# A change to a kernel

A Trainium2 kernel in Tile. Each change is traced through the code before it is run; then its result is given, and at the end why.

## The inputs

From the reference program:

~~~python
D_MODEL = 1024
BATCH = 1
SEQ = 256
DEPTH = 1
GRID_W = 64
NA_HEADS = 8
NA_HEAD_DIM = 64
NA_WIN_ROWS_MAX = 8
NA_WIN_COLS = 16
NA_WIDTH = NA_HEADS * NA_HEAD_DIM
MLA_HEADS = 8
MLA_Q_RANK = 256
MLA_KV_RANK = 128
MLA_NOPE_DIM = 64
MLA_ROPE_DIM = 32
MLA_V_DIM = 64
MLA_QK_DIM = MLA_NOPE_DIM + MLA_ROPE_DIM
MLA_WIDTH = MLA_HEADS * MLA_V_DIM
ROPE_THETA = 10000.0
ATTN_BLOCK = 128
IN_SPLITS = (NA_WIDTH, NA_WIDTH, NA_WIDTH, MLA_Q_RANK, MLA_KV_RANK, MLA_ROPE_DIM, D_MODEL, D_MODEL)
IN_COLS = 3 * NA_WIDTH + MLA_Q_RANK + MLA_KV_RANK + MLA_ROPE_DIM + 2 * D_MODEL
N_EXPERTS = 64
TOP_K = 8
N_GROUPS = 8
TOPK_GROUPS = 4
EXPERT_FF = 256
SHARED_FF = 256
ROUTED_SCALE = 2.5
MOE_CHUNK = 128
EPS = 1e-6
NEG_BIG = -1e30
kernel_name = "hybrid_na_mla_moe_encoder_block"
_drawn_inputs = setup_inputs
def setup_inputs(seed: int = 0) -> dict:
    key = jax.random.key(seed)
    ks = iter(jax.random.split(key, 32))
    f32 = jnp.float32
    nrm = lambda shape, s: jax.random.normal(next(ks), shape, f32) * s
    gain = lambda shape: 1.0 + 0.05 * jax.random.normal(next(ks), shape, f32)
    L, D, E, F = DEPTH, D_MODEL, N_EXPERTS, EXPERT_FF
    x = jax.random.normal(next(ks), (BATCH, SEQ, D), f32)
    c = jax.random.normal(next(ks), (BATCH, D), f32)
    positions = jnp.broadcast_to(jnp.arange(SEQ, dtype=jnp.int32)[None, :], (BATCH, SEQ))
    return {
        "x": x,
        "c": c,
        "positions": positions,
        "w_ada": nrm((L, D, 6 * D), 0.3 * D ** -0.5),
        "b_ada": nrm((L, 6 * D), 0.02),
        "g_norm1": gain((L, D)),
        "w_in": nrm((L, D, IN_COLS), D ** -0.5),
        "g_na_q": gain((L, NA_HEAD_DIM)),
        "g_na_k": gain((L, NA_HEAD_DIM)),
        "na_rpb": nrm((L, NA_HEADS, 2 * NA_WIN_ROWS_MAX - 1, 2 * NA_WIN_COLS - 1), 0.1),
        "g_q_lat": gain((L, MLA_Q_RANK)),
        "w_uq": nrm((L, MLA_Q_RANK, MLA_HEADS * MLA_QK_DIM), MLA_Q_RANK ** -0.5),
        "g_kv_lat": gain((L, MLA_KV_RANK)),
        "w_ukv": nrm((L, MLA_KV_RANK, MLA_HEADS * (MLA_NOPE_DIM + MLA_V_DIM)), MLA_KV_RANK ** -0.5),
        "g_mla_q": gain((L, MLA_QK_DIM)),
        "g_mla_k": gain((L, MLA_QK_DIM)),
        "w_proj_na": nrm((L, NA_WIDTH, D), NA_WIDTH ** -0.5),
        "w_proj_mla": nrm((L, MLA_WIDTH, D), MLA_WIDTH ** -0.5),
        "w_out": nrm((L, D, D), D ** -0.5),
        "g_norm2": gain((L, D)),
        "w_router": nrm((L, D, E), D ** -0.5),
        "e_bias": nrm((L, E), 0.01),
        "w_exp_gate": nrm((L, E, D, F), D ** -0.5),
        "w_exp_up": nrm((L, E, D, F), D ** -0.5),
        "w_exp_down": nrm((L, E, F, D), F ** -0.5),
        "w_sh_gate": nrm((L, D, SHARED_FF), D ** -0.5),
        "w_sh_up": nrm((L, D, SHARED_FF), D ** -0.5),
        "w_sh_down": nrm((L, SHARED_FF, D), SHARED_FF ** -0.5),
    }
def setup_inputs(seed=0):
    import zlib
    import numpy as np
    out = dict(_drawn_inputs(seed))
    spreads = {}
    factors = {'g_norm1': 8.0,
     'g_na_q': 8.0,
     'g_na_k': 8.0,
     'na_rpb': 8.0,
     'g_q_lat': 8.0,
     'w_uq': 3.877,
     'g_kv_lat': 8.0,
     'g_mla_q': 8.0,
     'g_mla_k': 8.0,
     'g_norm2': 3.712,
     'e_bias': 3.882}
    for name, (base, spread) in spreads.items():
        noise = np.random.default_rng([zlib.crc32(name.encode()), seed]).standard_normal(out[name].shape)
        drawn = base * np.exp(spread * noise) if base else spread * noise
        out[name] = __import__('jax').numpy.asarray(drawn.astype(out[name].dtype))
    for name, factor in factors.items():
        out[name] = (out[name] * factor).astype(out[name].dtype)
    return out
~~~

## The kernel

This version passes the check below. Parts that the changes do not touch are left out, as marked.

~~~python
import math
from contextlib import ExitStack
import numpy as np
import concourse.bass as bass
import concourse.tile as tile
from concourse import mybir
from concourse.masks import make_identity
from concourse._compat import with_exitstack
F32 = mybir.dt.float32
F32R = mybir.dt.float32r
BF = mybir.dt.bfloat16
I32 = mybir.dt.int32
AF = mybir.ActivationFunctionType
ALU = mybir.AluOpType
AX = mybir.AxisListType
ENG = mybir.EngineType
P = 128
S = 256
D = 1024
NT = 2
KD = D // P
H = 8
DH = 64
QR = 256
KVR = 128
ROPE = 32
QK = 96
E = 64
TOPK = 8
NG = 8
FF = 256
EPS = 1e-6
NEG = -1e30
CAP = 64
IN_COLS = 4000
@with_exitstack
def kernel_body(ctx, tc, x, c, positions, w_ada, b_ada, g_norm1, w_in, g_na_q, g_na_k,
                             na_rpb, g_q_lat, w_uq, g_kv_lat, w_ukv, g_mla_q, g_mla_k, w_proj_na,
                             w_proj_mla, w_out, g_norm2, w_router, e_bias, w_exp_gate, w_exp_up,
                             w_exp_down, w_sh_gate, w_sh_up, w_sh_down, out, dbg=None):
    nc = tc.nc
    ctx.enter_context(tc.manual_schedule())
    V, A, G, T, Y = nc.vector, nc.scalar, nc.gpsimd, nc.tensor, nc.sync
    def dump(name, ap):
        if dbg is not None and name in dbg:
            G.dma_start(dbg[name], ap)
    big = ctx.enter_context(tc.tile_pool(name="big", bufs=1))
    cst = ctx.enter_context(tc.tile_pool(name="cst", bufs=1))
    pst = ctx.enter_context(tc.tile_pool(name="pst", bufs=1, space=bass.MemoryType.PSUM))
    Sl = [big.tile([P, 4096], F32, name=f"S{i}") for i in range(5)]
    Dl = [big.tile([P, 2048], F32, name=f"D{i}") for i in range(4)]
    bias_t = big.tile([P, 3072], F32, name="bias_t")
    Dl.append(bias_t[:, 1024:])
    X = big.tile([P, NT, D], F32, name="X")
    gate2 = big.tile([P, D], F32, name="gate2")
    shb = big.tile([P, 4], F32, name="shb")
    B = [pst.tile([P, 512], F32, name=f"B{i}") for i in range(8)]
    class Ring:
        def __init__(self, tiles):
            self.t = tiles
            self.i = -1
        def __call__(self):
            self.i += 1
            return self.t[self.i % len(self.t)]
    def v3(t, a):
        return t.rearrange("p (a b) -> p a b", a=a)
    def flat(t):
        return t.rearrange("p a b -> p (a b)")
    def mm3(p, a, b, first, last):
        T.matmul(p, a[0], b[0], start=first, stop=False)
        T.matmul(p, a[0], b[1], start=False, stop=False)
        T.matmul(p, a[1], b[0], start=False, stop=last)
# ... lines 73 to 77 left out
    p1 = p1_stack.enter_context(tc.tile_pool(name="p1", bufs=1))
    Rh = p1.tile([P, 2, KD, S], F32R, name="Rh")
    Ry = p1.tile([P, 2, 2048], F32R, name="Ry")
    Rw = [p1.tile([P, 2, 2048], F32R, name=f"Rw{i}") for i in range(2)]
# ... lines 82 to 85 left out
    xn = v3(gates[0].rearrange("p k n -> p (k n)"), NT)
    bias = bias_t.rearrange("p (h m c) -> p h m c", h=H, m=6)
    gate1 = bias_t[:, :D]
    qk = Sl[0][:, :2048].rearrange("p (s t n) -> p s t n", s=2, t=NT)
    qkT = Sl[0][:, 2048:].rearrange("p (s a n) -> p s a n", s=2, a=4)
# ... lines 91 to 110 left out
    csb = p1.tile([P, KD], F32, name="csb")
# ... lines 112 to 116 left out
    for j in range(2):
        A.dma_start(modr[64 * j:64 * j + 64:32], bass.AP(
            tensor=b_ada.tensor, offset=b_ada.offset + 1024 * j, ap=[[128, 2], [256, 4], [1, 128]]))
    def load_a(i, k2=None):
        s = v3(Sl[i % 3], KD)
        lo, hi = (0, 256) if k2 is None else (128 * k2, 128 * k2 + 128)
        for j in range(2):
            Y.dma_start(s[:, :, 256 * j + lo:256 * j + hi], wada[:, :, 1024 * j + 256 * i + lo:1024 * j + 256 * i + hi])
    def load_w(k):
        d = Dl[k % 4]
        Y.dma_start(d[:, 0:1024], win[:, k, 0:1024])
        Y.dma_start(d[:, 1024:1440], win[:, k, 1536:1952])
    c_cols = (3072, 4096, 2048, 5120)
    def c_load(n):
        if n < 16:
            c0 = c_cols[n // 4] + 256 * (n % 4)
            Y.dma_start(v3(c_t[n], KD), wada[:, :, c0:c0 + 256])
# ... lines 134 to 142 left out
    flip = p1.tile([P, P], F32, name="flip")
    make_identity(nc, flip)
    idg = cst.tile([P, 3 * P], F32R, name="idg")
    V.tensor_copy(idg[:, P:2 * P], flip)
    ident = idg[:, P:2 * P].bitcast(F32)
    nwt = p1.tile([P, 96], F32, name="nwt")
    onec = cst.tile([P, 1], F32, name="onec")
    V.memset(onec, 1.0)
    G2 = cst.tile([P, KD], F32, name="G2")
    sh2 = cst.tile([P, KD], F32, name="sh2")
    rx2 = cst.tile([P, NT], F32, name="rx2")
    nhalf = cst.tile([P, NT], F32, name="nhalf")
    V.memset(nhalf, -0.5)
    onesf = p1.tile([P, P], F32, name="onesf")
    V.memset(onesf, 1.0)
    def rsqrt(dst, ss, cols, *means):
        v, y, t = [nwt[:, j * 32:j * 32 + cols] for j in range(3)]
        for c_, n in means:
            V.tensor_scalar(v[:, c_], ss[:, c_], 1.0 / n, EPS, op0=ALU.mult, op1=ALU.add)
        yi = y.bitcast(I32)
        V.tensor_scalar(yi, v.bitcast(I32), 1, None, op0=ALU.logical_shift_right)
        V.tensor_scalar(yi, yi, -1.0, float(0x5f3759df), op0=ALU.mult, op1=ALU.add)
        for i in range(3):
            V.scalar_tensor_tensor(t, y, -0.5, y, op0=ALU.mult, op1=ALU.mult)
            V.tensor_tensor(t, t, v, op=ALU.mult)
            V.scalar_tensor_tensor(dst if i == 2 else y, t, 1.5, y, op0=ALU.add, op1=ALU.mult)
    ALL = slice(None)
    V.memset(flip, 0.0)
    for z in range(2):
        f_ = flip[64 * z:64 * z + 64, 64 * z:64 * z + 64]
        G.affine_select(f_, f_, pattern=[[1, 64]], compare_op=ALU.not_equal, fill=1.0, base=-63, channel_multiplier=1)
    cmask = p1.tile([P, 64], F32, name="cmask")
    V.memset(cmask, 0.0)
    for z in range(2):
        lo, hi = cmask[64 * z:64 * z + 64, 0:48], cmask[64 * z:64 * z + 64, 16:64]
        G.affine_select(lo, lo, pattern=[[1, 48]], compare_op=ALU.is_ge, fill=NEG, base=-55, channel_multiplier=1)
        G.affine_select(hi, hi, pattern=[[-1, 48]], compare_op=ALU.is_ge, fill=NEG, base=70 - 16, channel_multiplier=-1)
    g1c = p1.tile([P, KD], F32, name="g1c")
    T.transpose(B[6][:, :KD], g1r, ident[:KD, :KD])
    V.tensor_copy(g1c, B[6][:, :KD])
    sc = p1.tile([P, KD, 32], F32, name="sc")
    V.memset(sc, 0.0)
    A.activation(sc[:, :, 0], csb, AF.Silu)
    ss = p1.tile([P, 2], F32, name="ss")
    rx = p1.tile([P, 2], F32, name="rx")
# ... lines 188 to 192 left out
    pos_i = p1.tile([P, NT], I32, name="pos_i")
# ... lines 194 to 200 left out
    gcol = p1.tile([P, 8], F32, name="gcol")
    gq8 = p1.tile([P, 1], F32, name="gq8")
    g_k2, gql, gkv, gmq, gmk = gcol[:, 1:2], gcol[:, 2:4], gcol[:, 4:5], gcol[:, 5:6], gcol[:, 6:7]
    b2c = p1.tile([P, 2, KD], F32, name="b2c")
    g2c = p1.tile([P, KD], F32, name="g2c")
# ... lines 206 to 208 left out
    ang = p1.tile([P, NT, 16], F32, name="ang")
    cosa = p1.tile([P, NT, 16], F32, name="cosa")
    nn = p1.tile([P, NT, 16], F32, name="nn")
    posf = p1.tile([P, NT], F32, name="posf")
    inv = p1.tile([P, 16], F32, name="inv")
# ... lines 214 to 234 left out
    sh1 = p1.tile([P, KD], F32, name="sh1")
    G1 = p1.tile([P, KD], F32, name="G1")
    def ada_first(i, k2=None):
        p = B[6]
        s = v3(Sl[i % 3], KD)
        js = range(4) if k2 is None else (k2, k2 + 2)
        for k in range(KD):
            for j in js:
                T.matmul(p[32 * j:32 * j + 32, 0:128], sc[:, k, :], s[:, k, 128 * j:128 * j + 128],
                         start=(k == 0), stop=(k == KD - 1))
        if k2 is None:
            V.tensor_tensor(modr[:, i], p[:, 0:128], modr[:, i], op=ALU.add)
        else:
            for j in js:
                r_ = slice(32 * j, 32 * j + 32)
                V.tensor_tensor(modr[r_, i], p[r_, 0:128], modr[r_, i], op=ALU.add)
# ... lines 251 to 272 left out
    def w1_split(k):
        d, e = Dl[k % 4][:, :1440], w1_st[(k + 1) % 3]
        A.copy(e[:, 0, :1440], d)
        V.tensor_tensor(e[:, 1, :1440], d, e[:, 0, :1440], op=ALU.subtract)
    LB = (1024, 1152, 1280, 1312)
# ... lines 278 to 293 left out
    NU = 18
    w_st = [Rw[0], Rw[1]] * 7 + [Rw[0], Rw[1], Ry, Rw[0]]
    def load_u(u, eng=Y):
        d = Dl[u % 2]
        if u >= NU:
            return
        if 10 <= u < 14:
            for s in range(2):
# ... lines 302 to 308 left out
    def split_hi(u, z):
        if u < NU:
            z_ = slice(1024 * z, 1024 * z + 1024)
            A.copy(w_st[u][:, 0, z_], Dl[u % 2][:, z_])
    def split_lo(u, z, now=True):
        if u < NU:
            z_ = slice(1024 * z, 1024 * z + 1024)
            V.tensor_tensor(w_st[u][:, 1, z_], Dl[u % 2][:, z_], w_st[u][:, 0, z_], op=ALU.subtract)
            if z and now:
                load_u(u + 2)
    def split_u(u):
        for z in range(2):
            split_hi(u, z)
        for z in range(2):
            split_lo(u, z)
    def w_u(u, n):
        return [v3(w_st[u][:, j], n) for j in range(2)]
    raw_b = [v3(Sl[1][:, 1536 * z:1536 * z + 1024], 4)[:, :, 0:219] for z in range(2)]
    def load_bias(z):
        for rr in range(2):
            Y.dma_start(raw_b[z][64 * rr:64 * rr + 64], bass.AP(
                tensor=na_rpb.tensor, offset=na_rpb.offset + 4 * z * 465 + (5 - rr) * 31 - 48,
                ap=[[1, 64], [465, 4], [1, 219]]))
    def mask_bias(z):
        for m in range(6):
            V.tensor_tensor(bias[:, 4 * z:4 * z + 4, m], raw_b[z][:, :, 31 * m:31 * m + 64],
                            cmask[:, None, :].to_broadcast([P, 4, 64]), op=ALU.add)
    r_mm, r_tr, r_sp = Ring([B[0], B[1], B[2]]), Ring([B[3], B[6]]), Ring([B[4], B[5]])
    def by_quarters(p, cols, w):
        for r in range(2):
            for j in range(4):
                T.matmul(p[32 * j:32 * j + 32], cols[:, 4 * r + j], w(4 * r + j), start=(r == 0), stop=(r == 1))
    def c_half(n):
        w = v3(c_t[n], KD)
        a_ = accs[n // 4 % 2][:, 256 * (n % 4):256 * (n % 4) + 256]
        p = B[6][:, 256:512] if n < 4 else r_tr()[:, :256]
        by_quarters(p, sc, lambda k: w[:, k])
        A.copy(a_, p)
        if n > 1:
            c_load({2: 5, 3: 6, 4: 7, 5: 8, 6: 9, 7: 16}.get(n, n + 2))
    def c_finish(q):
# ... lines 350 to 358 left out
        else:
# ... lines 360 to 363 left out
            if q == 3:
                return dst, ps
            for hf in range(2):
                n_ = slice(hf * 512, hf * 512 + 512)
                V.tensor_copy(dst[:, n_], ps[hf])
    def c_add(q):
        ac = accs[q % 2]
        V.tensor_tensor(ac[0:1], ac[0:1], (gate1, gate2)[q - 2][0:1], op=ALU.add)
    def c_base(q):
        Y.dma_start((gate1, gate2)[q - 2][0:1], b_ada[0:1, c_cols[q]:c_cols[q] + D])
    def warm(n):
        for i in range(n):
            T.matmul(B[5][:, :P], onesf, onesf, start=True, stop=True)
# ... lines 377 to 437 left out
    def v_tile(u):
        p = r_mm()
        w = w_u(u, KD)
        for t in range(NT):
            t_ = slice(t * 128, t * 128 + 128)
            for k in range(KD):
                mm3(p[:, t * 256:t * 256 + 256], (hH[:, k, t_], hL[:, k, t_]), (w[0][:, k], w[1][:, k]),
                    k == 0, k == KD - 1)
        A.copy(vna[:, :, u * 256:u * 256 + 256], v3(p, NT))
# ... lines 447 to 450 left out
    nas = p1.tile([P, 2, NT, H], F32, name="nas")
# ... lines 452 to 477 left out
    lr = p1.tile([P, NT, 2], F32, name="lr")
    rsqrt(lr.rearrange("p t j -> p (t j)"), lsp[:, 0:4], 4, (slice(0, 4, 2), QR), (slice(1, 4, 2), KVR))
    krr = p1.tile([P, NT, 32], F32, name="krr")
    V.tensor_copy(krr, lsp[:, 128:384].rearrange("p (t n) -> p t n", t=NT)[:, :, 96:128])
    def gate_block(b):
        p = r_mm()
        w = w_u(2 + b // 2, KD)
        n_ = slice((b % 2) * 128, (b % 2) * 128 + 128)
        for k in range(KD):
            mm3(p[:, :256], (w[0][:, k, n_], w[1][:, k, n_]), (hH[:, k], hL[:, k]), k == 0, k == KD - 1)
        A.copy(gates[b // 8][:, b % 8], p[:, :256])
    def na_transposes(s, a0):
        p = r_tr()
        for a in (a0, a0 + 1):
            for t in range(NT):
                o = (a - a0) * 256 + t * 128
                T.transpose(p[:, o:o + 128], qk[:, s, t, a * 128:(a + 1) * 128], ident if s else flip)
        dst = qkT[:, s, a0:a0 + 2].rearrange("p a n -> p (a n)")
        if s:
            A.activation(dst, p, AF.Copy, scale=g_k2)
        else:
            V.tensor_scalar(dst, p, gq8, None, op0=ALU.mult)
# ... lines 500 to 509 left out
    def mla_up(t):
        t_ = slice(t * 128, t * 128 + 128)
        for lo, n in ((0, 512), (512, 256)):
            p = r_mm()
            for j in range(2):
                T.matmul(p[:, :n], lat[:, j, t_], uq[:, j * 768 + lo:j * 768 + lo + n], start=(j == 0), stop=(j == 1))
            A.activation(qm[:, t].rearrange("p h n -> p (h n)")[:, lo:lo + n], p[:, :n], AF.Copy, scale=lr[:, t, 0:1])
        for hf in range(2):
            p = r_mm()
            n_ = slice(hf * 512, hf * 512 + 512)
            T.matmul(p, lat[:, 2, t_], ukv[:, n_], start=True, stop=True)
            A.activation(kvm[:, t].rearrange("p h n -> p (h n)")[:, n_], p, AF.Copy, scale=lr[:, t, 1:2])
    kr = p1.tile([P, NT, 32], F32, name="kr")
    ms = p1.tile([P, 2, NT, H], F32, name="ms")
    krs = p1.tile([P, NT], F32, name="krs")
    qsc = p1.tile([P, NT, H], F32, name="qsc")
    def rope(dst1, dst2, x1, x2, cs, sn, a_, b_):
        V.tensor_tensor(a_, x1, sn, op=ALU.mult)
        V.tensor_tensor(b_, x2, sn, op=ALU.mult)
        V.tensor_tensor(dst1, x1, cs, op=ALU.mult)
        V.tensor_tensor(dst2, x2, cs, op=ALU.mult)
        V.tensor_tensor(dst1, dst1, b_, op=ALU.subtract)
        V.tensor_tensor(dst2, dst2, a_, op=ALU.add)
    def mla_rope_k():
        rope(kr[:, :, 0:16], kr[:, :, 16:32], krr[:, :, 0:16], krr[:, :, 16:32], cosa, sina,
             tmp[:, 0, :, 0], tmp[:, 1, :, 0])
        for t in range(NT):
            V.scalar_tensor_tensor(tmp[:, 0, t, 0:2].rearrange("p a b -> p (a b)"), kr[:, t], 1.0, kr[:, t],
                                   op0=ALU.mult, op1=ALU.mult, accum_out=krs[:, t:t + 1])
    def mla_rope_q(t):
        cb = cosa[:, t, None, :].to_broadcast([P, H, 16])
        sb = sina[:, t, None, :].to_broadcast([P, H, 16])
        lo, hi = qm[:, t, :, 64:80], qm[:, t, :, 80:96]
        rope(lo, hi, lo, hi, cb, sb, tmp[:, 0, t], tmp[:, 1, t])
    def mla_squares(t):
        A.activation(scr[t], qm[:, t].rearrange("p h n -> p (h n)"), AF.Square)
        A.activation(scs[t].rearrange("p (h n) -> p h n", h=H), kvm[:, t, :, 0:64], AF.Square)
    def mla_sums(t):
        V.tensor_reduce(ms[:, 0, t], scr[t].rearrange("p (h n) -> p h n", h=H), axis=AX.X, op=ALU.add)
        V.tensor_reduce(ms[:, 1, t], scs[t].rearrange("p (h n) -> p h n", h=H), axis=AX.X, op=ALU.add)
        V.tensor_scalar(ms[:, 1, t], ms[:, 1, t], krs[:, t:t + 1], None, op0=ALU.add)
    def mla_prep3():
        mf = ms.rearrange("p s t h -> p (s t h)")
        rsqrt(mf, mf, 32, (ALL, QK))
        V.tensor_scalar(qsc, ms[:, 0], QK ** -0.5, None, op0=ALU.mult)
    def mla_prep4(t):
        V.tensor_tensor(km[:, t, :, 0:64], kvm[:, t, :, 0:64], ms[:, 1, t, :, None].to_broadcast([P, H, 64]),
                        op=ALU.mult)
        V.tensor_tensor(km[:, t, :, 64:96], kr[:, t, None, :].to_broadcast([P, H, 32]),
                        ms[:, 1, t, :, None].to_broadcast([P, H, 32]), op=ALU.mult)
    def mla_transposes(s, h0):
        src, dst, g_ = ((qm, qmT, gmq), (km, kmT, gmk))[s]
        p = r_tr()
        for h in (h0, h0 + 1):
            for t in range(NT):
                o = (h - h0) * 256 + t * 128
                T.transpose(p[:QK, o:o + 128], src[:, t, h], ident)
        d = dst[:QK, h0:h0 + 2].rearrange("p h n -> p (h n)")
        if s:
            A.activation(d, p[:QK], AF.Copy, scale=g_[:QK])
        else:
            V.tensor_scalar(d, p[:QK], g_[:QK], None, op0=ALU.mult)
    st = {}
    st_mx = p1.tile([P, 4, NT], F32, name="st_mx")
    st_sm = p1.tile([P, 4, NT], F32, name="st_sm")
    def att_s(kind, h):
        sp = r_sp()
        for t in range(NT):
            t_ = slice(t * 128, t * 128 + 128)
            if kind == 0:
                lo = 64 * (h % 2)
                T.matmul(sp[:, t * 256:(t + 1) * 256], qkT[lo:lo + 64, 0, h // 2, t_], qkT[lo:lo + 64, 1, h // 2],
                         start=True, stop=True)
            else:
                T.matmul(sp[:, t * 256:(t + 1) * 256], qmT[:QK, h, t_], kmT[:QK, h], start=True, stop=True)
        pr = r_pr()
        i = len(st) % 4
        mx, sm = st_mx[:, i], st_sm[:, i]
        if kind == 0:
            for t in range(NT):
                m0 = 2 - 2 * t
                V.tensor_tensor_reduce(pr[:, t], sp[:, t * 256:(t + 1) * 256],
                                       bias[:, h, m0:m0 + 4].rearrange("p m c -> p (m c)"), 1.0, -3e38,
                                       ALU.add, ALU.max, mx[:, t:t + 1])
            V.tensor_scalar(mx, mx, -1.0, None, op0=ALU.mult)
        else:
            V.tensor_reduce(mx, v3(sp, NT), axis=AX.X, op=ALU.max)
            V.scalar_tensor_tensor(mx, mx, -1.0, qsc[:, :, h], op0=ALU.mult, op1=ALU.mult)
        for t in range(NT):
            A.activation(pr[:, t], pr[:, t] if kind == 0 else sp[:, t * 256:(t + 1) * 256], AF.Exp,
                         bias=mx[:, t:t + 1], scale=1.0 if kind == 0 else qsc[:, t, h:h + 1], accum_out=sm[:, t:t + 1])
        st[kind, h] = pr, sm
    def att_n(kind, h):
        pr, sm = st[kind, h]
        V.reciprocal(sm, sm)
        for t in range(NT):
            V.tensor_scalar(pr[:, t], pr[:, t], sm[:, t:t + 1], None, op0=ALU.mult)
    def att_t(kind, h):
        pr = st[kind, h][0]
        p = r_tr()
        for kc in range(2):
            for t in range(NT):
                o = kc * 256 + t * 128
                T.transpose(p[:, o:o + 128], pr[:, t, kc * 128:(kc + 1) * 128], ident if kind else flip)
        pT = r_pT()
        A.copy(pT.rearrange("p k n -> p (k n)"), p)
        st[kind, h] = pT
    def att_y(kind, h):
        pT = st[kind, h]
        lo = 64 * (h % 2)
        yp = B[7]
        for kc in range(2):
            v_ = vna[:, kc, h * 64:(h + 1) * 64] if kind == 0 else kvm[:, kc, h, 64:128]
            T.matmul(yp[lo:lo + 64, :256], v_, pT[:, kc], start=(kc == 0), stop=(kc == 1))
        if h % 2:
            A.copy(yH[:, kind, h // 2], yp[:, :256])
            V.tensor_tensor(yL[:, kind, h // 2], yp[:, :256], yH[:, kind, h // 2], op=ALU.subtract)
    s_ord, d_ord = [1, 3, 0, 2, 4, 5], [2, 3, 0, 1, 4, 5]
    NS = 6
    w_exp = [(w_sh_gate[0], w_sh_up[0], w_sh_down[0])] + [
        (w_exp_gate[0, e], w_exp_up[0, e], w_exp_down[0, e]) for e in range(E)]
    def gu_w(i):
        return Sl[s_ord[i % NS]].rearrange("p (u k f) -> p u k f", u=2, k=KD)
    def dn_w(i):
        return v3(Dl[d_ord[i % NS]], 2)
    def load_gu(i, js=(0, 1), ks=slice(0, 8)):
        if i <= E:
            for j in js:
                Y.dma_start(gu_w(i)[:, j, ks], w_exp[i][j].rearrange("(p k) f -> p k f", k=KD)[:, ks])
    def load_dn(i):
        if i <= E:
            Y.dma_start(dn_w(i), w_exp[i][2].rearrange("(j p) d -> p j d" if i == 0 else "(p j) d -> p j d", j=2))
    p_pj = {}
    def proj(b, s):
        if s == 0:
            p_pj[b] = r_mm()
        w = [v3(w_st[10 + b // 2][:, j], 8) for j in range(2)]
        n_ = slice((b % 2) * 128, (b % 2) * 128 + 128)
        for a in range(4):
            mm3(p_pj[b][:, s * 256:s * 256 + 256], (w[0][:, 4 * s + a, n_], w[1][:, 4 * s + a, n_]),
                (yH[:, s, a], yL[:, s, a]), a == 0, a == 3)
    def gate_sigmoids(hf):
        for s in range(2):
            g_ = gates[s][:, 4 * hf:4 * hf + 4].rearrange("p b n -> p (b n)")
            A.activation(g_, g_, AF.Sigmoid)
    heads = [(0, h) for h in range(H)] + [(1, h) for h in range(H)]
    preps = {0: (lambda: mla_up(0), mla_rope_k),
             1: (lambda: mla_rope_q(0), lambda: mla_up(1), lambda: mla_squares(0)),
             2: (lambda: mla_sums(0), lambda: mla_rope_q(1)),
             3: (lambda: mla_sums(1),), 4: (mla_prep3,), 5: (lambda: mla_prep4(0),), 6: (lambda: mla_prep4(1),)}
    c_at = {3: 0, 9: 1}
    nb, n_c = 2, 4
    later = None
    for i in range(len(heads) + 3):
        if 1 <= i <= len(heads):
            att_n(*heads[i - 1])
        if 2 <= i < 16:
            split_hi(3 + nb // 2, nb % 2)
        if i < len(heads):
            att_s(*heads[i])
        if later:
            load_u(later, A if later < 10 else Y)
            later = None
        if 2 <= i < 16:
            split_lo(3 + nb // 2, nb % 2, False)
            if nb % 2:
                later = 5 + nb // 2
            gate_block(nb)
            nb += 1
        for f in preps.get(i, ()):
            f()
        if i in (7, 9, 11, 13):
            mla_transposes(0, i - 7)
            mla_transposes(1, i - 7)
        if i >= 3:
            att_y(*heads[i - 3])
        if 2 <= i < len(heads) + 2:
            att_t(*heads[i - 2])
        if i == 2:
            mla_squares(1)
        if i == 10:
            c_base(2)
        if i == 7:
            load_gu(2, (1,))
            load_dn(4)
        if i == 14:
            load_gu(0, (0,))
        if i == 1:
            mask_bias(1)
        if i in c_at:
            c_finish(c_at[i])
        if 16 <= i < 18:
            proj(i - 16, 0)
            split_hi(11, i - 16)
            split_lo(11, i - 16)
        while n_c < 16 and 5 * (n_c - 4) <= 3 * i + 2 and i < 16:
            c_half(n_c)
            n_c += 1
        if i == 0:
            for z in range(2):
                split_lo(3, z)
    gate_sigmoids(0)
    c_add(2)
    while n_c < 16:
        c_half(n_c)
        n_c += 1
    dump("yT", yH.bitcast(F32))
    V.tensor_copy(sc[:, :, 0], sh2)
    shs = sh_t[0][:, :512]
    def shift_sums():
        p = r_tr()
        by_quarters(p, sc, lambda k: gu_w(0)[:, :, k])
        A.copy(shs, p)
    def proj_out(b):
        A.copy(mH[:, b], gates[0][:, b])
        V.tensor_tensor(mL[:, b], gates[0][:, b], mH[:, b], op=ALU.subtract)
    for b in range(KD):
        u = 10 + b // 2
        if b % 2 == 0 and b:
            split_u(u + 1)
            if b == 4:
                c_finish(2)
            load_gu(*((0, (1,)), (2, (0,)), (3, (0,)))[b // 2 - 1])
        if b not in p_pj:
            proj(b, 0)
        if b == 3:
            gate_sigmoids(1)
        proj(b, 1)
        for s in range(2):
            V.tensor_tensor(gates[s][:, b], p_pj[b][:, s * 256:s * 256 + 256], gates[s][:, b], op=ALU.mult)
        V.tensor_tensor(gates[0][:, b], gates[0][:, b], gates[1][:, b], op=ALU.add)
        if b:
            proj_out(b - 1)
    proj_out(KD - 1)
    split_u(15)
    load_gu(3, (1,))
    wr, bbs, ebb = v3(Dl[3][:, :512], KD), Dl[3][:, 512:576], Dl[3][:, 576:640]
    Y.dma_start(wr, w_router[0].rearrange("(p k) e -> p k e", k=KD))
    Y.dma_start(ebb, bass.AP(tensor=e_bias.tensor, offset=e_bias.offset, ap=[[0, P], [1, E]]))
    c_base(3)
    load_dn(0)
    load_gu(4, (0,))
    def shared_scale(u):
        for k in range(KD):
            w_ = gu_w(0)[:, u, k]
            A.activation(w_, w_, AF.Copy, scale=G2[:, k:k + 1])
    ssp = p1.tile([P, NT, 4], F32, name="ssp")
    r_x = Ring([v3(gates[1][:, 2 * i:2 * i + 2].rearrange("p b n -> p (b n)"), NT) for i in range(2)])
    split_u(16)
    load_dn(2)
    for u in range(14, NU):
        p = r_mm()
        w = w_u(u, KD)
        n_ = slice(256 * (u - 14), 256 * (u - 13))
        for t in range(NT):
            t_ = slice(t * 128, t * 128 + 128)
            for k in range(KD):
                mm3(p[:, t * 256:t * 256 + 256], (mH[:, k, t_], mL[:, k, t_]), (w[0][:, k], w[1][:, k]),
                    k == 0, k == KD - 1)
        if u == 15:
            c_add(3)
        if u == 14:
            split_u(17)
            load_dn(3)
        if u == 15:
            shift_sums()
        if u == 16:
            for k in range(KD):
                T.matmul(B[7][:, E:2 * E], sh2[:, k:k + 1].to_broadcast([P, P]), wr[:, k],
                         start=(k == 0), stop=(k == KD - 1))
            V.tensor_tensor(wr, wr, G2[:, :, None].to_broadcast([P, KD, E]), op=ALU.mult)
            shared_scale(0)
        if u == 17:
            for i in range(4):
                o = 256 * (i % 2) + 128 * (i // 2)
                T.matmul(B[7][:, i:i + 1], shs[:, o:o + 128], onec, start=True, stop=True)
        pr = r_x()
        for t in range(NT):
            V.tensor_tensor(pr[:, t], p[:, t * 256:t * 256 + 256], gate1[:, n_], op=ALU.mult)
            V.tensor_tensor(X[:, t, n_], X[:, t, n_], pr[:, t], op=ALU.add)
            A.activation(pr[:, t], X[:, t, n_], AF.Square, accum_out=ssp[:, t, u - 14:u - 13])
    V.tensor_copy(shb, B[7][:, :4])
    V.tensor_copy(bbs, B[7][:, E:2 * E])
    dump("x1", X)
    V.tensor_reduce(rx2, ssp, axis=AX.X, op=ALU.add)
    V.tensor_scalar(rx2, rx2, 1.0 / D, EPS, op0=ALU.mult, op1=ALU.add)
    G.tensor_tensor(rx2, rx2, nhalf, op=ALU.pow)
    dst, ps = c_finish(3)
    load_gu(1)
    load_gu(4, (1,))
    p1_stack.close()
    p2 = ctx.enter_context(tc.tile_pool(name="p2", bufs=1))
    Sl.append(p2.tile([P, 4096], F32, name="S5"))
    Dl.append(p2.tile([P, 2048], F32, name="D5"))
    load_gu(5)
    xnH = p2.tile([P, NT, KD, P], F32R, name="xnH")
    xnL = p2.tile([P, NT, KD, P], F32R, name="xnL")
    def by_k(t):
        return X[:, t].rearrange("p (q k) -> p k q", k=KD)
    xg = p2.tile([P, 4, KD, 2 * CAP], F32, name="xg")
    xgf = xg.rearrange("p a k n -> p (a k n)")
    xr = v3(xgf[:, 2048:], 4)
    oh2 = [p2.tile([P, NT, 4, CAP], F32R, name=f"oh{i}") for i in range(2)]
    so2 = [p2.tile([P, S], F32R, name=f"so{i}") for i in range(2)]
    gsl2 = [bias_t[:, 960 + i:961 + i] for i in range(2)]
    yF = bias_t[:, :512]
    a_ = yF[:, :FF]
    aT = v3(bias_t[:, 512:768], 2)
    yHt = p2.tile([P, 2, 512], F32R, name="yHt")
    yLt = p2.tile([P, 2, 512], F32R, name="yLt")
    posm = v3(bias_t[:, 768:896], NT)
    cmax = p2.tile([1, 32], I32, name="cmax")
    iota = bias_t[:, 896:896 + CAP]
    sfree, lfree = [0], [1024]
    def tmp_(*shape, late=False):
        n = int(np.prod(shape))
        at = lfree if late else sfree
        t = (xgf if late else Dl[5])[:, at[0]:at[0] + n]
        at[0] += n
        assert at[0] <= 2048
        if len(shape) == 2:
            return t.rearrange("p (a b) -> p a b", a=shape[0])
        if len(shape) == 3:
            return t.rearrange("p (a b c) -> p a b c", a=shape[0], b=shape[1])
        return t
    diag = tmp_(NT, P, late=True)
    scores, mask = tmp_(NT, E, late=True), tmp_(NT, E, late=True)
    ltri = tmp_(NG, NG)
    ones_b, tri_b = tmp_(64, late=True).bitcast(BF), tmp_(64, late=True).bitcast(BF)
    mb = v3(tmp_(64, late=True).bitcast(BF), NT)
    cr = tmp_(E, late=True)[0:1]
    G.memset(xgf[:, :P], 1.0)
    xT = [B[0], B[1], B[2], B[4]]
    for k in range(KD):
        for t in range(NT):
            o = (k % 2) * 256 + t * 128
            T.transpose(xT[k // 2][:, o:o + 128], X[:, t, k::8], ident)
    for j in range(4):
        if j % 2:
            A.copy(xr[:, j], xT[j])
        else:
            V.tensor_copy(xr[:, j], xT[j])
    shared_scale(1)
    lg = B[7][:, :128].rearrange("p (t e) -> p t e", t=NT)
    for t in range(NT):
        for k in range(KD):
            o = (k % 2) * 256 + t * 128
            T.matmul(lg[:, t], xr[:, k // 2, o:o + 128], wr[:, k], start=(k == 0), stop=(k == KD - 1))
    for t in range(NT):
        V.tensor_scalar(diag[:, t], ident, rx2[:, t:t + 1], None, op0=ALU.mult)
    for hf in range(2):
        n_ = slice(hf * 512, hf * 512 + 512)
        V.tensor_copy(dst[:, n_], ps[hf])
    for t in range(NT):
        V.scalar_tensor_tensor(scores[:, t], lg[:, t], rx2[:, t:t + 1], bbs, op0=ALU.mult, op1=ALU.add)
    A.activation(scores, scores, AF.Sigmoid)
    for t in range(NT):
        A.activation(xnH[:, t], by_k(t), AF.Copy, scale=rx2[:, t:t + 1])
    p_sh = [B[4], B[6]]
    def shared_gu(j, uk):
        for i in uk:
            u, k = divmod(i, KD)
            T.matmul(p_sh[j][:, u * 256:u * 256 + 256], gu_w(0)[:, u, k, j * 128:j * 128 + 128],
                     xr[:, k // 2, (k % 2) * 256:(k % 2) * 256 + 256], start=(k == 0), stop=(k == KD - 1))
    shared_gu(0, range(16))
    for t in range(NT):
        T.matmul(B[2][:, 128 * t:128 * t + 128], xgf[:, :P], diag[:, t], start=True, stop=True)
    rxb = yF[:, 256:]
    A.copy(rxb, B[2][:, :256])
    G.iota(iota, pattern=[[1, CAP]], base=0, channel_multiplier=0, allow_small_or_imprecise_dtypes=True)
    G.memset(ones_b, 1.0)
    G.affine_select(tri_b, ones_b, pattern=[[1, P]], compare_op=ALU.is_gt, fill=0.0, base=0, channel_multiplier=-1)
    G.memset(ltri, 1.0)
    G.affine_select(ltri, ltri, pattern=[[1, NG], [-1, NG]], compare_op=ALU.is_gt, fill=0.0, base=0,
                    channel_multiplier=0)
    sel = tmp_(NT, E)
    V.tensor_tensor(sel, scores, ebb[:, None, :].to_broadcast([P, NT, E]), op=ALU.add)
    load_dn(1)
    s5 = sel.rearrange("p t (g a b) -> p (t g) a b", g=NG, b=2)
    hi1, lo1 = tmp_(16, 4), tmp_(16, 4)
    V.tensor_tensor(hi1, s5[:, :, :, 0], s5[:, :, :, 1], op=ALU.max)
    V.tensor_tensor(lo1, s5[:, :, :, 0], s5[:, :, :, 1], op=ALU.min)
    n = 4
    while n > 1:
        n //= 2
        hi2, lo2 = tmp_(16, n), tmp_(16, n)
        V.tensor_tensor(hi2, hi1[:, :, :n], hi1[:, :, n:2 * n], op=ALU.min)
        V.tensor_tensor(lo2, lo1[:, :, :n], lo1[:, :, n:2 * n], op=ALU.max)
        V.tensor_tensor(lo2, lo2, hi2, op=ALU.max)
        V.tensor_tensor(hi2, hi1[:, :, :n], hi1[:, :, n:2 * n], op=ALU.max)
        hi1, lo1 = hi2, lo2
    gs = tmp_(NT, NG)
    V.tensor_tensor(gs.rearrange("p t g -> p (t g)"), hi1[:, :, 0], lo1[:, :, 0], op=ALU.add)
    cg, ce, em = tmp_(NT, NG, NG), tmp_(NT, NG, NG), tmp_(NT, NG)
    for t in range(NT):
        o_ = gs[:, t, None, :].to_broadcast([P, NG, NG])
        m_ = gs[:, t, :, None].to_broadcast([P, NG, NG])
        V.tensor_tensor(cg[:, t], o_, m_, op=ALU.is_gt)
        V.tensor_tensor(ce[:, t], o_, m_, op=ALU.is_equal)
        V.tensor_tensor(ce[:, t], ce[:, t], ltri, op=ALU.mult)
    V.tensor_tensor(cg, cg, ce, op=ALU.add)
    V.tensor_reduce(em, cg, axis=AX.X, op=ALU.add)
    V.tensor_scalar(em, em, 3.5, None, op0=ALU.is_lt)
    eb_ = tmp_(NT, NG)
    V.tensor_scalar(eb_, em, -1.0, 1e30, op0=ALU.add, op1=ALU.mult)
    s3 = sel.rearrange("p t (g e) -> p (t g) e", g=NG)
    V.tensor_tensor(s3, s3, em.rearrange("p t g -> p (t g)")[:, :, None].to_broadcast([P, 16, 8]), op=ALU.mult)
    V.tensor_tensor(s3, s3, eb_.rearrange("p t g -> p (t g)")[:, :, None].to_broadcast([P, 16, 8]), op=ALU.add)
    m8, rep, gsum = tmp_(NT, 8), tmp_(NT, E, late=True), tmp_(NT, late=True)
# ... lines 919 to 935 left out
    NGRP = E // 4
    def pair_slot(R):
        return R % 4, R % 2
    def one_hot(oh, pos, e0, it):
        for t in range(NT):
            i_ = iota[:, None, :].to_broadcast([P, 2, CAP])
            p_ = posm[:, t, e0:e0 + 2, None].to_broadcast([P, 2, CAP])
            o_ = oh[:, t, 2 * pos:2 * pos + 2]
            if it == 0:
                V.tensor_tensor(o_, i_, p_, op=ALU.is_equal)
            else:
                V.scalar_tensor_tensor(o_, i_, float(CAP * it), p_, op0=ALU.add, op1=ALU.is_equal)
    def gather(oh, c0, n, dst, kk, p=None):
        w = n * CAP
        if p is None:
            p = gather_mm(oh, c0, n, kk)
        for k2 in range(2):
            k = kk * 2 + k2
            src = p[:, k2 * 256:k2 * 256 + w]
            d = dst(k)
            if n == 4:
                src = src.rearrange("p (a b) -> p a b", a=2)
            if k2:
                A.activation(d, src, AF.Identity, scale=G2[:, k:k + 1], bias=sh2[:, k:k + 1])
            else:
                V.tensor_scalar(d, src, G2[:, k:k + 1], sh2[:, k:k + 1], op0=ALU.mult, op1=ALU.add)
    def gather_mm(oh, c0, n, kk):
        w = n * CAP
        p = r_ga()
        for k2 in range(2):
            k = kk * 2 + k2
            i = 0
            for t in range(NT):
                for part in (xnH, xnL):
                    T.matmul(p[:, k2 * 256:k2 * 256 + w], part[:, t, k],
                             oh[:, t, c0:c0 + n].rearrange("p a b -> p (a b)"), start=(i == 0), stop=(i == 3))
                    i += 1
        return p
    def group_dst(g):
        s = 2 * (g % 2)
        return lambda k: xg[:, s:s + 2, k]
    def gate_up(p, slot, e0, ks):
        for k in ks:
            for j in range(2):
                T.matmul(p[64 * j:64 * j + 64], xg[:, slot, k, 64 * j:64 * j + 64],
                         gu_w(e0 + 1 + j)[:, :, k], start=(k == 0), stop=(k == KD - 1))
    def slot_side(oh, R, e0, side, w=CAP):
        pos = pair_slot(R)[1]
        q, so, gsl = r_co(), so2[side], gsl2[side]
        for t in range(NT):
            T.matmul(q[:, 256 - 256 * t:512 - 256 * t], oh[:, t, 2 * pos:2 * pos + 2].rearrange("p a b -> p (a b)"),
                     idg[:, t * P:t * P + 256], start=True, stop=True)
        A.copy(v3(so, 2), v3(q, 4)[:, 0::3])
        gq = q[:, P:3 * P].rearrange("p (c e) -> p e c", c=4)
        for z in range(P // w):
            r_, e = slice(w * z, w * z + w), e0 + z % 2
            V.tensor_reduce(gsl[r_], gq[r_, e:e + 1], axis=AX.X, op=ALU.add)
    def so_t(side, t, r_=slice(None)):
        return so2[side][r_, (1 - t) * P:(2 - t) * P]
    def act(p, n=FF):
        A.activation(a_[:, :n], p[:, 0:n], AF.Silu)
        V.tensor_tensor(a_[:, :n], a_[:, :n], p[:, n:2 * n], op=ALU.mult)
    def a_trans():
        for j in range(2):
            T.transpose(b_mi[:, j * 128:(j + 1) * 128], a_[:, j::2], ident)
        V.tensor_copy(aT.rearrange("p j n -> p (j n)"), b_mi[:, :256])
    def down_mm(e0, hf):
        p = r_yy()
        for j in range(2):
            for q in range(2):
                T.matmul(p[64 * q:64 * q + 64], aT[:, j, 64 * q:64 * q + 64],
                         dn_w(e0 + 1 + q)[:, j, hf * 512:hf * 512 + 512], start=(j == 0), stop=(j == 1))
        return p
    def down_out(p, hf, side):
        V.scalar_tensor_tensor(yF, p, gsl2[side], gate2[:, hf * 512:hf * 512 + 512], op0=ALU.mult, op1=ALU.mult)
        A.copy(yHt[:, hf], yF)
        V.tensor_tensor(yLt[:, hf], yF, yHt[:, hf], op=ALU.subtract)
    def down(e0, side):
        for hf in range(2):
            down_out(down_mm(e0, hf), hf, side)
    def combine(side, t, hfs=range(2)):
        so = so_t(side, t)
        for hf in hfs:
            n_ = slice(hf * 512, hf * 512 + 512)
            p = r_co()
            T.matmul(p, so, yHt[:, hf], start=True, stop=False)
            T.matmul(p, so, yLt[:, hf], start=False, stop=True)
            V.tensor_tensor(X[:, t, n_], X[:, t, n_], p, op=ALU.add)
# ... lines 1024 to 1037 left out
    def place32(R):
        return (oh2[(R // 2) % 2], (R - 1) % 4) if R + 1 < E // 2 else (oh2[(R // 2 + 1) % 2], (R - 2) % 4)
    def one_hot32(R, seen=False):
        e0, (oh, slot), pos = 2 * R, place32(R), pair_slot(R)[1]
        o_ = [oh[:, t, 2 * pos:2 * pos + 2].rearrange("p a b -> p (a b)") for t in range(NT)]
        for t in range(NT) if not seen else ():
            o4 = o_[t].rearrange("p (z e n) -> p z e n", z=2, e=2)
            for z in range(2):
                V.scalar_tensor_tensor(o4[:, z], iota[:, None, 0:32].to_broadcast([P, 2, 32]), float(CAP),
                                       posm[:, t, e0:e0 + 2, None].to_broadcast([P, 2, 32]),
                                       op0=ALU.add, op1=ALU.is_equal)
        return o_
    def gather32(R, last=None):
        slot = place32(R)[1]
        o_ = one_hot32(R, seen=not last)
        pg = [r_ga(), r_ga(), r_yy(), r_yy()]
        for k in range(KD):
# ... lines 1055 to 1068 left out
    def extra32(R, between, last=None):
# ... lines 1070 to 1074 left out
        for k in range(KD):
            for q in range(4):
                T.matmul(p[32 * q:32 * q + 32, :256], xg[:, slot, k, 32 * (q % 2):32 * (q % 2) + 32],
                         gu_w(e0 + 1 + q % 2)[:, :, k, 128 * (q // 2):128 * (q // 2) + 128],
                         start=(k == 0), stop=(k == KD - 1))
        if last:
# ... lines 1081 to 1084 left out
        slot_side(oh, R, e0, side, 32)
        if not last:
            act(p, FF // 2)
            between(range(3, 4))
# ... lines 1089 to 1095 left out
        for j in range(2):
            for q in range(4):
                T.matmul(p[32 * q:32 * q + 32], aT[:, 0, 64 * j + 32 * (q % 2):64 * j + 32 * (q % 2) + 32],
                         dn_w(e0 + 1 + q % 2)[:, j, 512 * (q // 2):512 * (q // 2) + 512],
                         start=(j == 0), stop=(j == 1))
        for hf in range(2):
# ... lines 1102 to 1107 left out
        def back(t, p):
            for y_ in (yHt, yLt):
                for hf in range(2):
                    r_ = slice(64 * hf, 64 * hf + 64)
                    T.matmul(p[hf], so_t(side, t, r_), y_[r_, 0], start=y_ is yHt, stop=y_ is yLt)
        def add(t, p):
            for hf in range(2):
                n_ = slice(hf * 512, hf * 512 + 512)
                V.tensor_tensor(X[:, t, n_], X[:, t, n_], p[hf], op=ALU.add)
        if last:
            pq = [[r_co(), r_co()], [r_ga(), r_ga()]]
            act(b_gu)
            back(0, pq[0])
            a_trans()
            back(1, pq[1])
            pd = [down_mm(e0, hf) for hf in range(2)]
            for t in range(NT):
                add(t, pq[t])
            last_out(pd)
        else:
            for t in range(NT):
                r_ = r_yy if t else r_co
                pq = [r_(), r_()]
                back(t, pq)
                add(t, pq)
            between(range(7, 8))
    yB = xgf[:, :512]
    def last_out(pd):
        down_out(pd[0], 0, 1)
        V.scalar_tensor_tensor(yB, pd[1], gsl2[1], gate2[:, 512:], op0=ALU.mult, op1=ALU.mult)
    def slots(R):
        return nc.values_load(cmax[0:1, R:R + 1], min_val=0, max_val=S, engines=[ENG.PE, ENG.DVE, ENG.Activation])
    def middle(R):
        gu = lambda ks: gate_up(b_gu, pair_slot(R)[0], 2 * R, ks)
        g, r = R // 2, R % 2
        oh_n = oh2[(g + 1) % 2]
        def last(t):
            if R:
                combine((R - 1) % 2, t)
        nv = slots(R)
        def foresee():
            if R + 1 < E // 2:
                tc.mark_branch_hint_location(f"o{R + 1}", "LikelyTaken", [ENG.PE])
        gu(range(0, 2))
        if r == 0 and g + 1 < NGRP:
            for z in range(2):
                one_hot(oh_n, pair_slot(R + z)[1], 2 * (R + 2 + z), 0)
        with tc.If(nv > CAP, label=f"o{R}") as over:
            with tc.If(nv <= CAP + 32) as few:
                if R + 1 < E // 2:
                    gather32(R, last)
                    extra32(R, gu)
                else:
                    extra32(R, gu, last)
            with few.Else():
                for t in range(NT):
                    last(t)
                extra(R, 1)
                with tc.If(nv > 2 * CAP):
                    extra(R, 2)
                    extra(R, 3)
                gu(range(2, 8))
                if R + 1 == E // 2:
                    act(b_gu)
                    a_trans()
                    last_out([down_mm(2 * R, hf) for hf in range(2)])
        with over.Else():
            foresee()
            gu(range(2, 3))
            last(0)
            gu(range(3, 5))
            last(1)
            gu(range(5, 8))
            if R + 1 == E // 2:
                act(b_gu)
                a_trans()
                last_out([down_mm(2 * R, hf) for hf in range(2)])
    for r in range(2):
        one_hot(oh2[0], pair_slot(r)[1], 2 * r, 0)
    for t in range(NT):
        V.scalar_tensor_tensor(xnL[:, t], by_k(t), rx2[:, t:t + 1], xnH[:, t], op0=ALU.mult, op1=ALU.subtract)
    gt = rep
    V.tensor_tensor(gt, scores, mask, op=ALU.mult)
    V.tensor_reduce(gsum, gt, axis=AX.X, op=ALU.add)
    V.reciprocal(gsum, gsum)
    for t in range(NT):
        V.tensor_scalar(gt[:, t], gt[:, t], gsum[:, t:t + 1], 2.5, op0=ALU.mult, op1=ALU.mult)
    for t in range(NT):
        gH, gL = [idg[:, 256 * t + 64 * i:256 * t + 64 * i + 64] for i in range(2)]
        V.tensor_copy(gH, gt[:, t])
        V.tensor_tensor(gL, gt[:, t], gH, op=ALU.subtract)
    V.tensor_copy(cr, pp[0:1, 2])
    V.tensor_tensor(cmax, cr[:, 0::2], cr[:, 1::2], op=ALU.max)
    dump("gates", gt)
    dump("posm", posm)
    for kk in range(4):
        gather(oh2[0], 0, 4, group_dst(0), kk)
    shared_gu(1, range(12, 16))
    load_gu(NS)
    slot_side(oh2[0], 0, 0, 0)
    shT, shF = v3(xgf[:, 2048:2560], 2), xgf[:, 2560:3072]
    for j in range(2):
        p = p_sh[j]
        for u in range(2):
            V.tensor_tensor(p[:, u * 256:u * 256 + 256], p[:, u * 256:u * 256 + 256], rxb, op=ALU.mult)
        A.activation(shT[:, j], p[:, 0:256], AF.Silu, bias=shb[:, 2 * j:2 * j + 1])
        V.scalar_tensor_tensor(shT[:, j], p[:, 256:512], shb[:, 2 * j + 1:2 * j + 2], shT[:, j],
                               op0=ALU.add, op1=ALU.mult)
    def shared_down(t):
        for hf in range(2):
            n_ = slice(hf * 512, hf * 512 + 512)
            p = r_yy()
            for j in range(2):
                T.matmul(p, shT[:, j, t * 128:(t + 1) * 128], dn_w(0)[:, j, n_], start=(j == 0), stop=(j == 1))
            V.tensor_tensor(shF, p, gate2[:, n_], op=ALU.mult)
            V.tensor_tensor(X[:, t, n_], X[:, t, n_], shF, op=ALU.add)
    for R in range(E // 2):
        g, r, e0 = R // 2, R % 2, 2 * R
        more = g + 1 < NGRP
        oh_n = oh2[(g + 1) % 2]
        middle(R)
        if R + 1 == E // 2:
            break
        for ks in (slice(0, 4), slice(4, 8)):
            for i in (NS + 1 + e0, NS + 2 + e0):
                load_gu(i, ks=ks)
        if R + 3 == E // 2:
            one_hot32(R + 2)
        act(b_gu)
        if R == 0:
            for t in range(NT):
                shared_down(t)
            load_dn(NS)
        slot_side(oh2[(R + 1) // 2 % 2], R + 1, e0 + 2, (R + 1) % 2)
        if R + 3 == E // 2:
            nv = slots(R + 2)
            with tc.If(nv > CAP):
                with tc.If(nv <= CAP + 32):
                    gather32(R + 2)
        pg = [gather_mm(oh_n, 0, 4, 2 * r)] if more else []
        a_trans()
        if more:
            pg.append(gather_mm(oh_n, 0, 4, 2 * r + 1))
        for i, p in enumerate(pg):
            gather(oh_n, 0, 4, group_dst(g + 1), 2 * r + i, p)
        if more or r == 0:
            down(e0, R % 2)
        for i in (NS + 1 + e0, NS + 2 + e0):
            load_dn(i)
    for hf in range(2):
        n_ = slice(hf * 512, hf * 512 + 512)
        for t in range(NT):
            if hf:
                p = r_ga()
                T.matmul(p, so_t(1, t).bitcast(F32), yB, start=True, stop=True)
                V.tensor_tensor(X[:, t, n_], X[:, t, n_], p, op=ALU.add)
            else:
                combine(1, t, (0,))
            (A if t else Y).dma_start(out[0, t * 128:(t + 1) * 128, n_], X[:, t, n_])
_INS = ['x', 'c', 'positions', 'w_ada', 'b_ada', 'g_norm1', 'w_in', 'g_na_q', 'g_na_k', 'na_rpb', 'g_q_lat',
        'w_uq', 'g_kv_lat', 'w_ukv', 'g_mla_q', 'g_mla_k', 'w_proj_na', 'w_proj_mla', 'w_out', 'g_norm2',
        'w_router', 'e_bias', 'w_exp_gate', 'w_exp_up', 'w_exp_down', 'w_sh_gate', 'w_sh_up', 'w_sh_down']
def kernel(**inputs):
    import concourse.bacc as bacc
    from concourse.bass_utils import run_bass_kernel_spmd
    nc = bacc.Bacc("TRN2", target_bir_lowering=False, num_devices=1)
    arrays, args = {}, []
    for name in _INS:
        a = np.ascontiguousarray(inputs[name])
        arrays[f"in_{name}_dram"] = a
        args.append(nc.dram_tensor(f"in_{name}_dram", a.shape, mybir.dt.from_np(a.dtype), kind="ExternalInput").ap())
    args.append(nc.dram_tensor("out_0_dram", (1, S, D), F32, kind="ExternalOutput").ap())
    with tile.TileContext(nc) as tc:
        kernel_body(tc, *args)
    r = run_bass_kernel_spmd(nc, [arrays], core_ids=[0])
    return r.results[0]["out_0_dram"]
~~~

## The check

Each version is built for the chip and then run in the instruction-level simulator with its race detector on. The run must end, and the outputs must be finite and agree with the reference within bounds. A version can fail by a data race, a semaphore race, a deadlock, NaN or inf, wrong values, a read of memory that it has not written, or a refusal by the build. The simulator fills memory that was never written with NaN and refuses most reads of bytes that still belong to an earlier tile. Tile gives a tile its slot at its first write; tiles of one tag take their slots in the order in which the code first writes them, while other ready work may be reordered; a deadlock over slots is found when the kernel is built. The race detector takes semaphore waits and drains, with what follows from them, as order. Queue order serves between TensorE's matmuls and transposes, except in the row-tile case below; on another engine it does not order a compute instruction's write after an earlier compute instruction's read, whatever the distance. It also counts as data races, when nothing orders them, two engines on one PSUM bank and 32-partition quadrant, reads included; two matmuls from different row tiles of one tiling mode into one bank and quadrant; and two Pool instructions in which different Q7 cores both read or both write the same 16 partitions, the cores being counted from each operand's start partition. A wait on an engine's compute instruction covers its earlier compute instructions. Most reads of SBUF or PSUM bytes last written under another tensor's name are refused, padding included.

## Change 1, to the kernel above

~~~diff
--- before.py
+++ after.py
@@ -632,14 +632,26 @@
         return Sl[s_ord[i % NS]].rearrange("p (u k f) -> p u k f", u=2, k=KD)
     def dn_w(i):
         return v3(Dl[d_ord[i % NS]], 2)
+    dyn = {}
     def load_gu(i, js=(0, 1), ks=slice(0, 8)):
         if i <= E:
+            if i > NS + 0:
+                if i not in dyn:
+                    dyn[i] = nc.values_load(ordi[0:1, i - 1:i], min_val=0, max_val=E - 1, engines=[ENG.SP])
+                for j in js:
+                    Y.dma_start(gu_w(i)[:, j, ks], (w_exp_gate, w_exp_up)[j][0, bass.ds(dyn[i], 1)].rearrange("o (p k) f -> p (o k) f", k=KD)[:, ks])
+                return
             for j in js:
                 Y.dma_start(gu_w(i)[:, j, ks], w_exp[i][j].rearrange("(p k) f -> p k f", k=KD)[:, ks])
     def load_dn(i):
         if i <= E:
+            if i > NS + 0:
+                Y.dma_start(dn_w(i), w_exp_down[0, bass.ds(dyn[i], 1)].rearrange("o (p j) d -> p (o j) d", j=2))
+                return
             Y.dma_start(dn_w(i), w_exp[i][2].rearrange("(j p) d -> p j d" if i == 0 else "(p j) d -> p j d", j=2))
     p_pj = {}
+    ordi = p1.tile([1, E], I32, name="ordi")
+    G.iota(ordi, pattern=[[1, E]], base=0, channel_multiplier=0)
     def proj(b, s):
         if s == 0:
             p_pj[b] = r_mm()
~~~

### Trace

1. The hunk, in order.
   - `dyn = {}` is a Python cache of SP register values.
   - `load_gu` for `i > NS + 0` (i ≥ 7) loads `ordi[0:1, i - 1:i]` into an SP register and addresses `w_exp_gate`/`w_exp_up` through `bass.ds`.
   - `load_dn` for i ≥ 7 reuses `dyn[i]` on `w_exp_down`.
   - `ordi` is a new `[1, E]` I32 tile in pool `p1`, 256 bytes per partition, filled by `G.iota`. No PSUM bank or explicit semaphore is touched.

2. Are the indices right? `w_exp[i]` for i ≥ 1 is expert i−1, and `ordi[i-1]` should hold i−1.
   - First trip, R=0: i = 7, 8 give experts 6, 7. A middle trip, R=14: i = 35, 36 give 34, 35. The last effective trip, R=28: i = 63, 64 give 62, 63. At R=29, i = 65 is stopped by `if i <= E`.
   - `min_val=0, max_val=E - 1` covers all of these, so the intended values match the old static ones.

3. Can `load_dn` meet a missing `dyn` key? `load_dn(NS)` is i=6 and keeps the static path. Each loop trip calls `load_gu(i, ks=ks)` for both i before `load_dn(i)`. The second `ks` half reuses the cached value. The lookup closes on `if i not in dyn`.

4. Do the shapes agree? `[1, 1024, 256]` through `o (p k) f -> p (o k) f`, k=8, gives `[128, 8, 256]`, as before. The down form gives `[128, 2, 1024]`. The axis `o` has size 1, so the element order is unchanged.

5. Is the iota legal? It is on Pool, into SBUF, one partition, int32. The Trainium skill gives `iota` to GPSIMD. The first write of `ordi` is under its own name.

6. When is `ordi` read? Calls before the pool ends use i = 0 to 4, and `load_gu(5)` and `load_gu(NS)` are also ≤ 6, so none takes the new branch. Then comes `p1_stack.close()`, followed by `p2 = ctx.enter_context(tc.tile_pool(name="p2", bufs=1))`. The first read is `load_gu(7)` in the R loop, after `middle(0)`. Every read of `ordi` therefore happens after its pool has been closed. Do its bytes survive?

7. Bytes of `p2` per partition: S5 16384, D5 8192, xnH 8192, xnL 8192, xg 16384, oh 4096, so 2048, yHt 4096, yLt 4096, cmax 128. The sum is 71808.
   `big`: 81920 + 32768 + 12288 + 8192 + 4096 + 32 = 139296. `cst`: 1536 + 5 × 32 = 1696. Together 140992.
   The Trainium skill's SBUF page puts the usable space at about 208 KiB, 212992 bytes, which leaves about 72000 for `p1` or `p2`.

8. Could `ordi` lie beyond `p2`? In `p1`, `ssp` follows it (32 bytes). If `p1` fits and both pools begin at the same base, `ordi` starts no later than 72000 − 32 − 256 = 71712, below 71808. It must overlap the end of `p2`.
   Visible `p1` tiles are Rh, Ry and Rw at 65536 plus small tiles of about 4.5 KB, so `ordi` begins near or above 70048. `yLt` spans 67584 to 71680 and `cmax` 71680 to 71808. The overlap is in the upper half of `yLt` and perhaps `cmax`.

9. Does `p1` still fit? Visible tiles total about 70080, and several lines are left out, so the sum may be incomplete. A refusal for space remains possible.

10. Who rewrites the bytes? `V.tensor_tensor(yLt[:, hf], yF, yHt[:, hf], op=ALU.subtract)` with hf=1 runs in `down(0, 0)` at R=0, on all 128 partitions, partition 0 included. `cmax` is written even earlier by `V.tensor_tensor(cmax, cr[:, 0::2], cr[:, 1::2], op=ALU.max)`. At R=1, `load_gu(9)` reads `ordi[0:1, 8:9]`, whose bytes were last written under another tile's name. No line refills `ordi`.

11. Could this surface otherwise? If the closed pool's release counted the late reads, the write of `yLt` would wait for reads that come after it: a build deadlock. If nothing orders them, SP's read and Vector's write also race. The printed lines do not settle the builder's handling, but none of these paths keeps `ordi` valid.

12. Weighing: indices, shapes and keys close. The fault is the lifetime: a table in `p1` read throughout the `p2` phase, over bytes given to `yLt` or `cmax`. It is met by R=1 on every schedule. The likely report is a refused read of bytes belonging to another tile; a build deadlock, a space refusal or a race is less likely.

Verdict before the run: it reads memory that it has not written, or goes out of bounds (chance of passing: 7 in 100).

### Result

The version deadlocked.

~~~text
DeadlockException: Deadlock detected!
  line 1292, in kernel: with tile.TileContext(nc) as tc:
~~~

## Trying a fix

Step 11 found this fault, where a closed pool's release counts late reads. The message shows only `DeadlockException` at the `TileContext` exit and names no tile; `ordi` in `p1`, first read by `load_gu(7)`, fits. Step 7's totals leave 192 bytes for its 256, so printed-unused `bias_t` columns are the place.

~~~diff
--- before.py
+++ after.py
@@ -638,5 +638,5 @@
             if i > NS + 0:
                 if i not in dyn:
-                    dyn[i] = nc.values_load(ordi[0:1, i - 1:i], min_val=0, max_val=E - 1, engines=[ENG.SP])
+                    dyn[i] = nc.values_load(ordi[0:1, i - NS - 1:i - NS], min_val=0, max_val=E - 1, engines=[ENG.SP])
                 for j in js:
                     Y.dma_start(gu_w(i)[:, j, ks], (w_exp_gate, w_exp_up)[j][0, bass.ds(dyn[i], 1)].rearrange("o (p k) f -> p (o k) f", k=KD)[:, ks])
@@ -651,6 +651,4 @@
             Y.dma_start(dn_w(i), w_exp[i][2].rearrange("(j p) d -> p j d" if i == 0 else "(p j) d -> p j d", j=2))
     p_pj = {}
-    ordi = p1.tile([1, E], I32, name="ordi")
-    G.iota(ordi, pattern=[[1, E]], base=0, channel_multiplier=0)
     def proj(b, s):
         if s == 0:
@@ -833,4 +831,6 @@
     cmax = p2.tile([1, 32], I32, name="cmax")
     iota = bias_t[:, 896:896 + CAP]
+    ordi = bias_t[0:1, 962:962 + E - NS].bitcast(I32)
+    G.iota(ordi, pattern=[[1, E - NS]], base=NS, channel_multiplier=0)
     sfree, lfree = [0], [1024]
     def tmp_(*shape, late=False):
~~~

`bias_t` lives in `big`, so reads in the R loop no longer hold back a `p2` tile. Columns 962 to 1019 hold 6 to 63 for i = 7 to 64, beyond `gsl2` and below `Dl[4]`; `gate1` has had its last use. No space is added. The risks are a left-out line that uses those columns, and a fault in the register loads or dynamic DMAs that the deadlock hid. The table's own arithmetic closes, so a pass is likelier than not. Chance of passing: 77 in 100.

The patched version passed the check.

The pass confirms that moving `ordi` out of `p1` removes the deadlock; it does not name the tile that waited, and the patched version was not run on a chip. The patch cures the lifetime fault and keeps the dynamic loads for i = 7 to 64. It gives up 58 columns of `bias_t`; that no left-out line uses them rested on the printed lines, and the run found no conflict. No other printed line shows the slip.

## Why change 1 failed

The rule that decides is Tile's: a tile is released only after all its accessors, and by default every tile of a later pool over the closed pool's bytes waits at its first write for all of that pool's users, late ones included. Here the last accessor, the register load for `load_gu(64)`, stands behind the `p2` work that would be held up. Before the change no printed line read a `p1` tile after `p1_stack.close()`, and the expert addresses were static. Which first write waited is not shown.

On a chip. The build stops while the instructions are being ordered, so no program exists and nothing reaches a chip.

The trace in hindsight. Step 6 found the right place, but step 10 went wrong: "whose bytes were last written under another tile's name". It assumed that `yLt` or `cmax` could be written over `ordi` while reads of it remained. A release waits for every accessor, late ones included, so such an overwrite cannot be scheduled. Step 11 stated the true path, "a build deadlock", then said that the printed lines do not settle it, and step 12 ranked it below a stale read. Step 12's claim that the fault "is met by R=1 on every schedule" is false too, because no schedule is completed and trip R=1 is never run. The closed pool and the reads up to `load_gu(64)` showed the cycle before the run.

The race in step 11 falls with the same rule. Step 9's "about 70080" leaves out the 256 bytes of `ordi`; the visible total is about 70336, and the run reported a deadlock, not a space refusal. The patched version adds nothing to `p1`, so it has neither the lifetime fault nor that space risk. The sums for `p2` (71808) and for `big` plus `cst` (140992) recount correctly.

To carry over. When a change adds a tile to a pool that is closed midway, list its last read; if data or a fixed engine order (here `tc.manual_schedule()`) holds that read behind the first write of a later tile over its bytes, or behind work that needs that write, expect a deadlock at build rather than a stale read, because the write waits for the release and the release waits for that read. A read after the close that stands behind no access to the later pool's tiles, nor behind work that needs one, likely only delays them.
